# A change to a kernel

A Trainium2 kernel in Tile for eight cores. Each change is traced through the code before it is run; then its result is given, and at the end why.

## The inputs

From the reference program:

~~~python
D_MODEL = 4096
BATCH = 1
SEQ = 256
DEPTH = 1
GRID_W = 64
CTX_LEN = 256
HEAD_DIM = 128
D_ATT = D_MODEL // 2
N_Q_HEADS = D_ATT // HEAD_DIM
N_KV_HEADS = N_Q_HEADS // 4
Q_PER_KV = N_Q_HEADS // N_KV_HEADS
D_KV = N_KV_HEADS * HEAD_DIM
D_LRU = D_MODEL // 2
LRU_BLOCKS = 16
LRU_BLOCK_DIM = D_LRU // LRU_BLOCKS
CONV_WIDTH = 4
CONV_PAD = (2, 1)
LRU_C = 8.0
ROPE_THETA = 10000.0
Q_BLOCK = 128
D_MIX = D_ATT + D_LRU
D_IN = D_ATT + 2 * D_KV + D_ATT + D_LRU + D_LRU
SPLITS = (D_ATT, D_ATT + D_KV, D_ATT + 2 * D_KV, 2 * D_ATT + 2 * D_KV, 2 * D_ATT + 2 * D_KV + D_LRU)
EPS = 1e-6
kernel_name = "hymba_rglru_gqa_dit_layer"
_drawn_inputs = setup_float32
def setup_float32(seed: int = 0) -> dict:
    key = jax.random.key(0)
    ks = jax.random.split(key, 20)
    f32 = jnp.float32
    nrm = lambda k, shape, s: jax.random.normal(k, shape, f32) * s
    a0 = jax.random.uniform(ks[16], (DEPTH, 2, D_LRU), f32, 0.9, 0.999)
    a_base = a0 ** (1.0 / LRU_C)
    lam = jnp.log(a_base) - jnp.log1p(-a_base)
    return {
        "x": nrm(ks[0], (BATCH, SEQ, D_MODEL), 1.0),
        "c": nrm(ks[1], (BATCH, D_MODEL), 1.0),
        "ctx": nrm(ks[2], (BATCH, CTX_LEN, D_MODEL), 1.0),
        "c_ctx": nrm(ks[3], (D_MODEL,), 1.0),
        "w_ada": nrm(ks[4], (DEPTH, D_MODEL, 3 * D_MODEL), D_MODEL ** -0.5),
        "b_ada": nrm(ks[5], (DEPTH, 3 * D_MODEL), 0.01),
        "norm_w": 1.0 + nrm(ks[6], (DEPTH, D_MODEL), 0.01),
        "w_in": nrm(ks[7], (DEPTH, D_MODEL, D_IN), D_MODEL ** -0.5),
        "q_norm_w": 1.0 + nrm(ks[8], (DEPTH, HEAD_DIM), 0.01),
        "k_norm_w": 1.0 + nrm(ks[9], (DEPTH, HEAD_DIM), 0.01),
        "conv_w": nrm(ks[10], (DEPTH, CONV_WIDTH, D_LRU), CONV_WIDTH ** -0.5),
        "conv_b": nrm(ks[11], (DEPTH, D_LRU), 0.01),
        "lru_wa": nrm(ks[12], (DEPTH, 2, LRU_BLOCKS, LRU_BLOCK_DIM, LRU_BLOCK_DIM), LRU_BLOCK_DIM ** -0.5),
        "lru_ba": nrm(ks[13], (DEPTH, 2, D_LRU), 0.01),
        "lru_wx": nrm(ks[14], (DEPTH, 2, LRU_BLOCKS, LRU_BLOCK_DIM, LRU_BLOCK_DIM), LRU_BLOCK_DIM ** -0.5),
        "lru_bx": nrm(ks[15], (DEPTH, 2, D_LRU), 0.01),
        "lru_lambda": lam,
        "out_norm_att": 1.0 + nrm(ks[17], (DEPTH, D_ATT), 0.01),
        "out_norm_lru": 1.0 + nrm(ks[18], (DEPTH, D_LRU), 0.01),
        "w_out": nrm(ks[19], (DEPTH, D_MIX, D_MODEL), D_MIX ** -0.5),
    }
def setup_float32(seed=0):
    import zlib
    import numpy as np
    out = dict(_drawn_inputs(seed))
    spreads = {}
    factors = {'b_ada': 4.221,
     'norm_w': 8.0,
     'q_norm_w': 8.0,
     'k_norm_w': 8.0,
     'conv_b': 8.0,
     'lru_ba': 64.0,
     'lru_bx': 64.0,
     'out_norm_att': 63.911,
     'out_norm_lru': 63.83}
    for name, (base, spread) in spreads.items():
        noise = np.random.default_rng([zlib.crc32(name.encode()), seed]).standard_normal(out[name].shape)
        drawn = base * np.exp(spread * noise) if base else spread * noise
        out[name] = __import__('jax').numpy.asarray(drawn.astype(out[name].dtype))
    for name, factor in factors.items():
        out[name] = (out[name] * factor).astype(out[name].dtype)
    return out
def setup_inputs():
    return {k: jnp.asarray(v).astype(jnp.bfloat16) for k, v in setup_float32(0).items()}
~~~

## The kernel

This version passes the check below. Parts that the changes do not touch are left out, as marked.

~~~python
import numpy as np
import ml_dtypes
import concourse.bass as bass
from concourse import mybir
from concourse.libnrt import PhysicalAddress, TRN2_NUM_CORES_PER_NODE
from concourse.kernels.custom_comms.operand import DstId, remote_transfer
from concourse.kernels.custom_comms.subchip_allgather import plan
BF = mybir.dt.bfloat16
F32 = mybir.dt.float32
ALU = mybir.AluOpType
ACT = mybir.ActivationFunctionType
AX = mybir.AxisListType
GROUP = [list(range(8))]
MESH = ("core_a", "core_b", "hbm")
def input_shard_spec():
    return {
        "conv_w": (None, None, MESH),
        "conv_b": (None, MESH),
# ... lines 19 to 27 left out
def rope_consts():
    d = np.arange(128)
    f = 10000.0 ** (-(d % 32) / 32.0)
    tok = np.arange(256)
    pos = np.where(d[:, None] < 64, (tok // 64)[None, :], (tok % 64)[None, :])
    ang = pos * f[:, None]
    cs = np.concatenate([np.cos(ang), np.sin(ang)], axis=1).astype(np.float32)
    rot = np.zeros((128, 128), np.float32)
    for m in range(128):
        if (m % 64) < 32:
            rot[m + 32, m] = -1.0
        else:
            rot[m - 32, m] = 1.0
    return cs, rot
def kernel(tc, ins, outs):
    nc = tc.nc
    cs_np, rot_np = rope_consts()
    ident_d = nc.inline_tensor(np.eye(128).astype(ml_dtypes.bfloat16), name="ident_d")
    cs_d = nc.inline_tensor(cs_np, name="cs_d")
# ... lines 47 to 53 stand in the diff
            tc.manual_schedule(engines={mybir.EngineType.PE, mybir.EngineType.SP}):
        loads = []
        def big(out, in_, depth=3):
            i = nc.sync.dma_start(out=out, in_=in_)
            if len(loads) >= depth:
                tc.add_manual_dep(i.ins, loads[-depth].ins.name, SYNC, reason="throttle")
            loads.append(i)
            return i
        wada_t, win_t, wo = {}, {}, {}
        def load_wada(h, q, kind):
            t = sb.tile([128, 8, 256], BF, name="wada", tag="w4", bufs=18)
            big(t[:], w_ada[q * 1024:(q + 1) * 1024, :].rearrange("(k p) c -> p k c", p=128)
                [:, :, bass.ds(pid * 256 + kind * 4096 + h * 2048, 256)])
            wada_t[h, q, kind] = t
        COLS = {"kv": (2048, 128), "q": (0, 256), "xl": (5120, 256), "ga": (3072, 256), "gl": (7168, 256)}
        kv_off = 2048 + (pid % 2) * 512 + (pid // 2) * 128
        w_in_v = w_in.rearrange("(h k p) c -> h p k c", h=2, p=128)
        def load_win(h, names):
            for n in names:
                for g in range(2):
                    off, wd = COLS[n]
                    t = sb.tile([128, 8, wd], BF, name=f"win_{n}{h}{g}", tag="wkv" if wd == 128 else "w4",
                                bufs=4 if wd == 128 else 18)
                    win_t[n, h, g] = t
                    big(t[:], w_in_v[h][:, 8 * g:8 * g + 8, bass.ds(kv_off if n == "kv" else pid * wd + off, wd)])
        def load_wo(c, i):
            t = sb.tile([128, 8, 256], BF, name="wo", tag="w4", bufs=18)
            big(t[:], w_out[i * 1024:(i + 1) * 1024, :].rearrange("(k p) c -> p k c", p=128)[:, :, c * 256:(c + 1) * 256])
            wo[c, i] = t
        xs = sb.tile([128, 4, 512], BF, name="xs", tag="xs")
        for s in range(2):
            for h in range(2):
                src = ins["x" if s == 0 else "ctx"][0].rearrange("(t p) d -> p t d", p=128)
                nc.sync.dma_start(out=xs[:, 2 * s:2 * s + 2, h * 256:(h + 1) * 256],
                                  in_=src[:, :, bass.ds(pid * 256 + h * 2048, 256)])
        crow = sb.tile([64, 128], BF, name="crow")
        nc.scalar.dma_start(out=crow[0:32, :], in_=ins["c"][0].rearrange("(r p) -> r p", p=128))
        nc.scalar.dma_start(out=crow[32:64, :], in_=ins["c_ctx"].rearrange("(r p) -> r p", p=128))
        ident = sb.tile([128, 128], BF, name="ident")
        nc.scalar.dma_start(out=ident[:], in_=ident_d[:])
# ... lines 94 to 113 stand in the diff
        nc.vector.memset(onesf[:], 1.0)
        pw = sb.tile([128, 4], F32, name="pw")
# ... lines 116 to 124 stand in the diff
                cc.remote_dma_broadcast_einops(dst, src, remote_sem=recv, repeat="R p f -> S p R f")
                cc.wait_inc(recv, 16, acquire=[dst])
        def pair_gather(dst, src, stream):
            with tc.collective(replica_groups=GROUP, shared_outs=[dst[:]], sems=2, stream=stream) as cc:
                arrived, passed = cc.sems
                told = cc.remote_sem_update_broadcast(passed).ins
                n = TRN2_NUM_CORES_PER_NODE if plan(2, 0) == plan(2, 1) else 4 * TRN2_NUM_CORES_PER_NODE
                for arm in tc.SwitchCoreId([mybir.EngineType.Pool], n=n):
                    me = plan(2, arm.node_id_4 & 1)[arm.pa.phys]
                    sends = []
                    for w in me.writes:
                        pa = PhysicalAddress.from_phys(w.dst)
                        sends.append(remote_transfer(
                            dst_ids=[DstId(rid=pa.rid, pnc=pa.pnc)], dma_engine_mask=w.engines,
                            remote_sem=arrived.sem, src=src, dst=dst[:, me.rank]))
                    cc.remote_dma_fused(sends)
                cc.wait_inc(arrived, 16, acquire=[dst[:]])
                cc.wait_inc(passed, told.remote_sem_inc(), acquire=[dst[:]])
        def rsqrt(out, in_, scale, eps, n, nm):
            m = sb.tile([128, n], F32, name="ms_" + nm)
            nc.vector.tensor_scalar(out=m[:], in0=in_, scalar1=scale, scalar2=eps, op0=ALU.mult, op1=ALU.add)
            nc.gpsimd.tensor_tensor(out=out, in0=m[:], in1=pw[:, 0:n], op=ALU.pow)
        def split(hi, lo, src):
            nc.vector.tensor_copy(out=hi, in_=src)
            nc.vector.tensor_tensor(out=lo, in0=src, in1=hi, op=ALU.subtract)
        ssq = sb.tile([128, 4], F32, name="ssq")
        junk = sb.tile([128, 512], F32, name="junk", tag="dk")
        for t in range(4):
            nc.scalar.activation(out=junk[:], in_=xs[:, t], func=ACT.Square, accum_out=ssq[:, t:t + 1])
        ssq_all = sb.tile([128, 8, 4], F32, name="ssq_all")
        gather(ssq_all[:], ssq[:], "ssq")
        pt = ps.tile([128, 64], BF, name="pt", tag="m", bufs=2)
        nc.tensor.transpose(pt[:], crow[:], ident[0:64, 0:64])
# ... lines 158 to 160 left out
        nc.scalar.activation(out=cth[:], in_=cT[:], func=ACT.Tanh, scale=0.5)
        nc.vector.scalar_tensor_tensor(out=cth[:], in0=cth[:], scalar=1.0, in1=cT[:], op0=ALU.add, op1=ALU.mult)
# ... lines 163 to 165 left out
        nc.vector.tensor_scalar(out=sch, in0=cv, scalar1=0.5, scalar2=None, op0=ALU.mult)
        nc.vector.scalar_tensor_tensor(out=sc[:, :, 2:4].rearrange("p k s -> p s k"), in0=cv, scalar=0.5, in1=sch,
                                       op0=ALU.mult, op1=ALU.subtract)
# ... lines 169 to 171 left out
        rsqrt(rs[:], ssum[:], 1.0 / 4096, 1e-6, 4, "x")
        rhi = sb.tile([128, 4], BF, name="rhi")
        rlo = sb.tile([128, 4], F32, name="rlo")
        split(rhi[:], rlo[:], rs[:])
        drs = sb.tile([128, 4, 2, 128], BF, name="drs")
        for t in range(4):
            nc.vector.tensor_scalar(out=drs[:, t, 0], in0=ident[:], scalar1=rs[:, t:t + 1], scalar2=None, op0=ALU.mult)
            nc.vector.tensor_scalar(out=drs[:, t, 1], in0=ident[:], scalar1=rlo[:, t:t + 1], scalar2=None, op0=ALU.mult)
        xT = sb.tile([128, 4, 512], F32, name="xT", tag="x8")
        def transpose_x(js):
            for j in js:
                px = ps.tile([128, 512], F32, name="px", tag=("ga", "gl")[j % 2])
                for t in range(4):
                    for e in range(2):
                        nc.tensor.matmul(px[:, t * 128:(t + 1) * 128], lhsT=xs[:, t, j * 128:(j + 1) * 128],
                                         rhs=drs[:, t, e], start=t == 0 and e == 0, stop=e == 1, skip_group_check=True)
                nc.scalar.copy(out=xT[:, j], in_=px[:])
        pr = sb.tile([128, 48], F32, name="pr")
        spn = sb.tile([128, 4], F32, name="spn")
        bg = sb.tile([128, 8], F32, name="bg")
        nh = sb.tile([128, 4], F32, name="nh")
        cwd = sb.tile([128, 8, 128], BF, name="cwd")
        def params():
            pt2 = ps.tile([128, 48], BF, name="pt2", tag="m", bufs=2)
            nc.tensor.transpose(pt2[:, 0:N_PRM], prm[0:N_PRM, :], ident[0:N_PRM, 0:N_PRM])
            nc.vector.tensor_copy(out=pr[:, 0:N_PRM], in_=pt2[:, 0:N_PRM])
        def derived_params():
            lam = pr[:, R_LM:R_LM + 4]
            sp1 = sb.tile([128, 4], F32, name="sp1")
            nc.scalar.activation(out=sp1[:], in_=lam, func=ACT.Abs)
            nc.scalar.activation(out=sp1[:], in_=sp1[:], func=ACT.Exp, scale=-1.0)
            nc.scalar.activation(out=sp1[:], in_=sp1[:], func=ACT.Ln, bias=1.0)
            sp4 = sb.tile([128, 4], F32, name="sp4")
            nc.vector.tensor_scalar(out=sp4[:], in0=lam, scalar1=-1.0, scalar2=0.0, op0=ALU.mult, op1=ALU.max)
            nc.vector.tensor_tensor(out=spn[:], in0=sp1[:], in1=sp4[:], op=ALU.add)
            nc.vector.tensor_scalar(out=spn[:], in0=spn[:], scalar1=-4.0, scalar2=None, op0=ALU.mult)
            nc.vector.tensor_scalar(out=bg[:], in0=pr[:, R_BA:R_BA + 8], scalar1=0.5, scalar2=None, op0=ALU.mult)
            nc.vector.tensor_scalar(out=nh[:], in0=pr[:, R_NA:R_NA + 4], scalar1=0.5, scalar2=None, op0=ALU.mult)
            for i in range(8):
                nc.gpsimd.tensor_scalar(out=cwd[:, i], in0=ident[:], scalar1=pr[:, R_CW + i:R_CW + i + 1], scalar2=1.0,
                                        op0=ALU.mult, op1=ALU.mult)
        hT = {}
        def modulate(h, hooks={}):
            pm = ps.tile([128, 2, 2, 4], F32, name="pm", tag="m", bufs=2)
            first = True
            for q in range(4):
                for kind in range(2):
                    wt = wada_t[h, q, kind]
                    for k in range(8):
                        for jj in range(2):
                            nc.tensor.matmul(pm[:, kind, jj, :], lhsT=wt[:, k, jj * 128:(jj + 1) * 128],
                                             rhs=sc[:, q * 8 + k, :], start=first, stop=(q == 3 and k == 7),
                                             skip_group_check=True)
                            first = False
                if q in hooks:
                    hooks[q]()
            mb = sb.tile([128, 2, 2, 2], F32, name=f"mb{h}")
# ... lines 229 to 240 stand in the diff
                for s in range(2):
                    o, i = hs[:, jj * 512 + s * 256:jj * 512 + s * 256 + 256], xT[:, 2 * h + jj, s * 256:s * 256 + 256]
                    if s == 0:
                        nc.vector.tensor_scalar(out=o, in0=i, scalar1=ma[:, jj, s:s + 1], scalar2=mb[:, 0, jj, s:s + 1],
                                                op0=ALU.mult, op1=ALU.add)
                    else:
                        nc.scalar.activation(out=o, in_=i, func=ACT.Identity, scale=ma[:, jj, s:s + 1],
                                             bias=mb[:, 0, jj, s:s + 1])
            hT[h] = sb.tile([128, 8, 1032], BF, name=f"hT{h}", tag=f"hT{h}")[:, :, 0:1024]
            gather(hT[h], hs[:], f"h{h}")
# ... lines 251 to 266 stand in the diff
                                             rhs=mv[:, 0:256], start=st and b == 0, stop=sp, skip_group_check=True)
        L = ("gl", "ga")
        modulate(0, {1: params, 2: lambda: transpose_x((0, 1))})
        load_win(0, ("xl", "kv", "q"))
        transpose_x((2, 3))
        derived_params()
# ... lines 273 to 281 stand in the diff
        rot = sb.tile([128, 128], BF, name="rot")
        nc.sync.dma_start(out=rot[:], in_=rot_d[:])
        lw = sb.tile([128, 2, 4, 128], BF, name="lw")
        nc.sync.dma_start(out=lw[:, 0], in_=ins["lru_wa"][0].rearrange("d b i j -> i (d b) j"))
# ... lines 286 to 326 stand in the diff
            ti = sb.tile([128, 512], BF, name="ti", tag="ti", bufs=2)
            nc.scalar.activation(out=ti[:], in_=zx[:], func=ACT.Tanh, scale=0.5, bias=bg[:, 4 + i:5 + i])
            nc.scalar.activation(out=a[:], in_=a[:], func=ACT.Exp, scale=spn[:, i:i + 1], bias=spn[:, i:i + 1])
            g = sb.tile([128, 512], BF, name=f"lg{i}")
            nc.vector.scalar_tensor_tensor(out=g[:], in0=ti[:], scalar=1.0, in1=src, op0=ALU.add, op1=ALU.mult)
# ... lines 332 to 435 stand in the diff
            nc.vector.tensor_scalar(out=nb[:], in0=mx[:], scalar1=sq[:, i:i + 1], scalar2=-1.0, op0=ALU.mult, op1=ALU.mult)
            P = sb.tile([128, 512], BF, name="P", tag="P", bufs=4)
            sm = sb.tile([128, 1], F32, name="sm", tag="sm", bufs=4)
            nc.scalar.activation(out=P[:], in_=pS[i][:], func=ACT.Exp, scale=sq[:, i:i + 1], bias=nb[:], accum_out=sm[:])
            rc = sb.tile([128, 1], F32, name="rc", tag="rc", bufs=4)
# ... lines 441 to 446 stand in the diff
            hd, t = i // 2, i % 2
# ... lines 448 to 472 stand in the diff
                    nc.tensor.matmul(pss[:, t:t + 1], lhsT=sq_b[:, b, t * 128:(t + 1) * 128], rhs=ones[:, 0:1],
                                     start=b == 0, stop=b == 1)
            nc.vector.tensor_copy(out=pay[:, 256:258], in_=pss[:])
            al = mix_all[:, 0 if name == "l" else 1]
            gather(al, pay[:], "mix" + name)
            tot = sb.tile([128, 2], F32, name="tot_" + name)
            nc.vector.reduce_sum(out=tot[:], in_=al[:, :, 256:258].rearrange("p r t -> p t r"), axis=AX.X)
# ... lines 480 to 496 stand in the diff
                for j in range(4):
                    nc.tensor.matmul(pg[:, j], lhsT=wg[q][:, k, j * 128:(j + 1) * 128], rhs=sc[:, q * 4 + k, 0::2],
                                     start=(q == 0 and k == 0 and j == 0), stop=(q == 7 and k == 3), skip_group_check=True)
        gcol = sb.tile([128, 4], F32, name="gcol")
        nc.vector.tensor_tensor(out=gcol[:], in0=pg[:, :, 0], in1=pr[:, R_GT:R_GT + 4], op=ALU.add)
        nc.vector.tensor_tensor(out=gcol[:], in0=gcol[:], in1=pg[:, :, 1], op=ALU.add)
        dg = sb.tile([128, 4, 128], F32, name="dg", tag="dk")
        for j in range(4):
            nc.vector.tensor_scalar(out=dg[:, j], in0=identf[:], scalar1=gcol[:, j:j + 1], scalar2=None, op0=ALU.mult)
        pgb = ps.tile([128, 512], F32, name="pgb", tag="m", bufs=2)
        for j in range(4):
            nc.tensor.matmul(pgb[:, j * 128:(j + 1) * 128], lhsT=onesf[:], rhs=dg[:, j], start=True, stop=True)
        gate = sb.tile([128, 512], F32, name="gate", tag="lb0")
# ... lines 510 to 536 stand in the diff
                gather(oall, ob[:], f"o{c}{t}")
                nc.sync.dma_start(out=out_v[c, t * 128:(t + 1) * 128], in_=oall)
~~~

## The check

Each version is built for the chip and then run in the instruction-level simulator with its race detector on. The run must end, and the outputs must be finite and agree with the reference within bounds. A version can fail by a data race, a semaphore race, a deadlock, NaN or inf, wrong values, a read of memory that it has not written, or a refusal by the build. The simulator fills memory that was never written with NaN and refuses most reads of bytes that still belong to an earlier tile. Tile gives a tile its slot at its first write; tiles of one tag take their slots in the order in which the code first writes them, while other ready work may be reordered; a deadlock over slots is found when the kernel is built.

## Change 1, to the kernel above

~~~diff
--- before.py
+++ after.py
@@ -47,7 +47,7 @@
     rot_d = nc.inline_tensor(rot_np.astype(ml_dtypes.bfloat16), name="rot_d")
     SYNC = mybir.DependencyInfo(mybir.DependencyClass.Sync, mybir.DependencyReason.DATA)
     pid = nc.sync.partition_id()
-    vpid = nc.vector.partition_id()
+    apid = nc.scalar.partition_id()
     w_in, w_ada, w_out = ins["w_in"][0], ins["w_ada"][0], ins["w_out"][0]
     b_ada = ins["b_ada"][0]
     with tc.sbuf_pool(name="sb", bufs=1) as sb, tc.psum_pool(name="ps", bufs=1) as ps, \
@@ -94,20 +94,23 @@
         prm = sb.tile([48, 128], BF, name="prm")
         R_SH, R_SC, R_GT, R_NW, R_QN, R_KN, R_CW, R_CB = 0, 4, 8, 12, 16, 17, 18, 26
         R_BA, R_BX, R_LM, R_NA, R_NL, N_PRM = 28, 32, 36, 40, 42, 44
-        small = []
-        for h in range(2):
-            for row, src in ((R_SH, b_ada[0:4096]), (R_SC, b_ada[4096:8192]), (R_NW, ins["norm_w"][0])):
-                small.append((prm[row + 2 * h:row + 2 * h + 2, :],
-                              src[bass.ds(pid * 256 + h * 2048, 256)].rearrange("(r p) -> r p", p=128)))
-        small.append((prm[R_GT:R_GT + 4, :], b_ada[bass.ds(pid * 512 + 8192, 512)].rearrange("(r p) -> r p", p=128)))
+        for r in range(2):
+            nc.scalar.dma_start(
+                out=prm[R_SH + 4 * r:R_SH + 4 * r + 4, :],
+                in_=b_ada[0:8192].rearrange("(m y) -> m y", m=4)[:, bass.ds(apid * 256 + r * 128, 128)])
+            nc.scalar.dma_start(
+                out=prm[R_NW + 2 * r:R_NW + 2 * r + 2, :],
+                in_=ins["norm_w"][0].rearrange("(m y) -> m y", m=2)[:, bass.ds(apid * 256 + r * 128, 128)])
+        nc.scalar.dma_start(out=prm[R_GT:R_GT + 4, :],
+                            in_=b_ada[bass.ds(apid * 512 + 8192, 512)].rearrange("(r p) -> r p", p=128))
         for row, key in ((R_QN, "q_norm_w"), (R_KN, "k_norm_w")):
-            small.append((prm[row:row + 1, :], ins[key][:, :]))
-        small.append((prm[R_CW:R_CW + 8, :], ins["conv_w"][0].rearrange("k (b p) -> (k b) p", p=128)))
-        small.append((prm[R_CB:R_CB + 2, :], ins["conv_b"][0].rearrange("(b p) -> b p", p=128)))
+            nc.gpsimd.dma_start(out=prm[row:row + 1, :], in_=ins[key][:, :])
+        nc.gpsimd.dma_start(out=prm[R_CW:R_CW + 8, :], in_=ins["conv_w"][0].rearrange("k (b p) -> (k b) p", p=128))
+        nc.gpsimd.dma_start(out=prm[R_CB:R_CB + 2, :], in_=ins["conv_b"][0].rearrange("(b p) -> b p", p=128))
         for row, key in ((R_BA, "lru_ba"), (R_BX, "lru_bx"), (R_LM, "lru_lambda")):
-            small.append((prm[row:row + 4, :], ins[key][0].rearrange("d (b p) -> (d b) p", p=128)))
+            nc.gpsimd.dma_start(out=prm[row:row + 4, :], in_=ins[key][0].rearrange("d (b p) -> (d b) p", p=128))
         for row, key in ((R_NA, "out_norm_att"), (R_NL, "out_norm_lru")):
-            small.append((prm[row:row + 2, :], ins[key][0].rearrange("(b p) -> b p", p=128)))
+            nc.gpsimd.dma_start(out=prm[row:row + 2, :], in_=ins[key][0].rearrange("(b p) -> b p", p=128))
         ones = sb.tile([128, 128], BF, name="ones")
         nc.vector.memset(ones[:], 1.0)
         onesf = sb.tile([128, 128], F32, name="onesf")
@@ -116,9 +119,6 @@
         nc.vector.memset(pw[:], -0.5)
         for i, (q, kind) in enumerate((q, kind) for q in range(4) for kind in range(2)):
             load_wada(0, q, kind)
-            if i < 4:
-                for o, src in small[4 * i:4 * i + 4]:
-                    nc.sync.dma_start(out=o, in_=src)
         def gather(dst, src, stream):
             with tc.collective(replica_groups=GROUP, shared_outs=[dst], sems=1, stream=stream) as cc:
                 (recv,) = cc.sems
@@ -229,12 +229,12 @@
             for kind in range(2):
                 nc.vector.tensor_tensor(
                     out=mb[:, kind], in0=pm[:, kind, :, 0:2],
-                    in1=pr[:, 4 * kind + 2 * h:4 * kind + 2 * h + 2].unsqueeze(2).to_broadcast([128, 2, 2]), op=ALU.add)
+                    in1=pr[:, 2 * kind + h:8:4].unsqueeze(2).to_broadcast([128, 2, 2]), op=ALU.add)
             nc.vector.tensor_tensor(out=mb[:], in0=mb[:], in1=pm[:, :, :, 2:4], op=ALU.add)
             ma = sb.tile([128, 2, 2], F32, name=f"ma{h}")
             nc.vector.scalar_tensor_tensor(
                 out=ma[:], in0=mb[:, 1], scalar=1.0,
-                in1=pr[:, R_NW + 2 * h:R_NW + 2 * h + 2].unsqueeze(2).to_broadcast([128, 2, 2]),
+                in1=pr[:, R_NW + h:R_NW + 4:2].unsqueeze(2).to_broadcast([128, 2, 2]),
                 op0=ALU.add, op1=ALU.mult)
             hs = sb.tile([128, 1024], BF, name=f"hs{h}", tag="hs")
             for jj in range(2):
@@ -251,16 +251,16 @@
         acc = {n: ps.tile([128, 512], F32, name="a_" + n, tag=n) for n in ("xl0", "xl1", "kv", "q")}
         def project(h, names, ks=range(16)):
             for k in ks:
+                st, sp = h == 0 and k == 0, h == 1 and k == 15
+                mv = hT[h][:, k // 2, (k % 2) * 512:(k % 2) * 512 + 512]
                 for n in names:
-                    wt = win_t[n, h, k // 8]
-                    st, sp = h == 0 and k == 0, h == 1 and k == 15
-                    mv = hT[h][:, k // 2, (k % 2) * 512:(k % 2) * 512 + 512]
+                    wt = win_t[n[:2] if n[:2] == "xl" else n, h, k // 8]
                     if n == "kv":
                         nc.tensor.matmul(acc[n][:], lhsT=wt[:, k % 8, :], rhs=mv, start=st, stop=sp, skip_group_check=True)
-                    elif n == "xl":
-                        for b in range(2):
-                            nc.tensor.matmul(acc[f"xl{b}"][:], lhsT=wt[:, k % 8, b * 128:(b + 1) * 128], rhs=mv,
-                                             start=st, stop=sp, skip_group_check=True)
+                    elif n in ("xl0", "xl1"):
+                        b = int(n[2])
+                        nc.tensor.matmul(acc[n][:], lhsT=wt[:, k % 8, b * 128:(b + 1) * 128], rhs=mv,
+                                         start=st, stop=sp, skip_group_check=True)
                     else:
                         for b in range(2):
                             nc.tensor.matmul(acc[n][:, b * 256:(b + 1) * 256], lhsT=wt[:, k % 8, b * 128:(b + 1) * 128],
@@ -273,9 +273,7 @@
         for q in range(4):
             for kind in range(2):
                 load_wada(1, q, kind)
-        project(0, ("xl",))
-        project(0, ("kv",))
-        project(0, ("q",))
+        project(0, ("kv", "xl0", "xl1"))
         load_win(0, L)
         cs = sb.tile([128, 2, 256], F32, name="cs")
         nc.sync.dma_start(out=cs[:].rearrange("p a t -> p (a t)"), in_=cs_d[:])
@@ -286,41 +284,37 @@
         nc.sync.dma_start(out=lw[:, 1], in_=ins["lru_wx"][0].rearrange("d b i j -> i (d b) j"))
         identf = sb.tile([128, 128], F32, name="identf")
         nc.gpsimd.tensor_copy(out=identf[:], in_=ident[:])
-        modulate(1)
+        modulate(1, {0: lambda: project(0, ("q",), range(0, 6)), 1: lambda: project(0, ("q",), range(6, 11)),
+                     2: lambda: project(0, ("q",), range(11, 16))})
         acc.update({n: ps.tile([128, 512], F32, name="a_" + n, tag=n) for n in L})
         project(0, L)
-        load_win(1, ("xl", "kv", "q"))
-        project(1, ("xl",))
-        load_win(1, L)
+        load_win(1, ("kv", "xl", "q"))
+        project(1, ("kv",))
+        kvs = sb.tile([128, 512], F32, name="kvs")
+        nc.scalar.copy(out=kvs[:], in_=acc["kv"][:])
+        kv2 = sb.tile([128, 2, 512], F32, name="kv2", tag="x8")
+        pair_gather(kv2, kvs[:], "kv")
         xp = sb.tile([128, 2, 2, 260], BF, name="xp")
         nc.gpsimd.memset(xp[:], 0.0)
         u = sb.tile([128, 2, 768], BF, name="u")
-        for b in range(2):
+        a_t, b_t, th, hst = {}, {}, {}, {}
+        qtr = sb.tile([128, 1], F32, name="qtr")
+        nc.vector.memset(qtr[:], 0.25)
+        def lru_pad(b):
             nc.vector.tensor_copy(out=xp[:, b, :, 2:258], in_=acc[f"xl{b}"][:].rearrange("p (s t) -> p s t", s=2))
-        project(1, ("kv",), range(0, 8))
-        for b in range(2):
+        def lru_conv(b):
             pc = ps.tile([128, 2, 256], F32, name="pc", tag="m", bufs=2)
             for k in range(4):
                 nc.tensor.matmul(pc[:], lhsT=cwd[:, k * 2 + b], rhs=xp[:, b, :, k:k + 256], start=k == 0, stop=k == 3)
             cb = pr[:, R_CB + b:R_CB + b + 1]
             nc.scalar.activation(out=u[:, b, 256:768], in_=pc[:].rearrange("p s t -> p (s t)"), func=ACT.Identity, bias=cb)
             nc.vector.tensor_copy(out=u[:, b, 0:256], in_=u[:, b, 512:768])
-        project(1, ("kv",), range(8, 16))
-        kvs = sb.tile([128, 512], F32, name="kvs")
-        nc.scalar.copy(out=kvs[:], in_=acc["kv"][:])
-        kv2 = sb.tile([128, 2, 512], F32, name="kv2", tag="x8")
-        pair_gather(kv2, kvs[:], "kv")
-        for q in range(4):
-            wg = sb.tile([128, 8, 512], BF, name="wg", tag="w8", bufs=4) if False else None
-        a_t, b_t, th, hst = {}, {}, {}, {}
-        qtr = sb.tile([128, 1], F32, name="qtr")
-        nc.vector.memset(qtr[:], 0.25)
         def lru_gates(b, d):
             src = u[:, b, 0:512] if d == 0 else u[:, b, 256:768]
             i = d * 2 + b
             za = ps.tile([128, 512], F32, name="za", tag="xl0")
             nc.tensor.matmul(za[:], lhsT=lw[:, 0, i], rhs=src, start=True, stop=True)
-            zx = ps.tile([128, 512], F32, name="zx", tag="xl1")
+            zx = ps.tile([128, 512], F32, name="zx", tag="kv")
             nc.tensor.matmul(zx[:], lhsT=lw[:, 1, i], rhs=src, start=True, stop=True)
             a = sb.tile([128, 512], F32, name=f"la{i}", tag=f"la{i}")
             nc.scalar.activation(out=a[:], in_=za[:], func=ACT.Tanh, scale=0.5, bias=bg[:, i:i + 1])
@@ -332,104 +326,111 @@
             a2 = sb.tile([128, 512], F32, name=f"lb{i}", tag=f"lb{i}")
             nc.gpsimd.tensor_tensor(out=a2[:], in0=a[:], in1=a[:], op=ALU.mult)
             a_t[b, d], b_t[b, d], th[b, d] = a, g, a2
-        def lru_scan(b, d):
-            m = th[b, d]
-            nc.scalar.activation(out=m[:], in_=th[b, d][:], func=ACT.Sqrt, scale=-0.25, bias=qtr[:, 0:1])
-            nc.vector.tensor_tensor(out=m[:], in0=m[:], in1=b_t[b, d][:], op=ALU.mult)
-            hh = a_t[b, d]
-            v = slice(None) if d == 0 else slice(None, None, -1)
-            nc.vector.tensor_tensor_scan(out=hh[:, v], data0=a_t[b, d][:, v], data1=m[:, v], initial=0.0,
-                                         op0=ALU.mult, op1=ALU.add)
-            hst[b, d] = hh
+        def lru_scans(b):
+            for d in range(2):
+                m = th[b, d]
+                nc.scalar.activation(out=m[:], in_=th[b, d][:], func=ACT.Sqrt, scale=-0.25, bias=qtr[:, 0:1])
+            for d in range(2):
+                m = th[b, d]
+                nc.vector.tensor_tensor(out=m[:], in0=m[:], in1=b_t[b, d][:], op=ALU.mult)
+                hh = a_t[b, d]
+                v = slice(None) if d == 0 else slice(None, None, -1)
+                nc.vector.tensor_tensor_scan(out=hh[:, v], data0=a_t[b, d][:, v], data1=m[:, v], initial=0.0,
+                                             op0=ALU.mult, op1=ALU.add)
+                hst[b, d] = hh
+        project(1, ("xl0",))
+        load_win(1, L)
+        lru_pad(0)
+        project(1, ("q",), range(0, 10))
+        lru_conv(0)
+        kraw = kv2[:, 0]
+        ksq = sb.tile([128, 512], F32, name="ksq", tag="qt2")
+        nc.scalar.activation(out=ksq[:], in_=kraw, func=ACT.Square)
+        vraw = sb.tile([128, 512], BF, name="vraw")
+        nc.scalar.copy(out=vraw[:], in_=kv2[:, 1])
+        project(1, ("q",), range(10, 16))
         lru_gates(0, 0)
-        project(1, ("q",), range(0, 8))
+        pks = ps.tile([128, 4], F32, name="pks", tag="m", bufs=2)
+        for i in range(4):
+            nc.tensor.matmul(pks[:, i:i + 1], lhsT=ksq[:, i * 128:(i + 1) * 128], rhs=onesf[:, 0:1], start=True, stop=True)
+        rk = sb.tile([128, 4], F32, name="rk")
+        rsqrt(rk[:], pks[:], 1.0 / 128, 1e-6, 4, "k")
+        dk = sb.tile([128, 4, 128], F32, name="dk", tag="dk")
+        for i in range(4):
+            nc.vector.tensor_scalar(out=dk[:, i], in0=identf[:], scalar1=rk[:, i:i + 1], scalar2=None, op0=ALU.mult)
+        project(1, ("xl1",), range(0, 6))
         lru_gates(0, 1)
-        project(1, ("q",), range(8, 16))
-        lru_gates(1, 0)
-        project(1, L, range(0, 2))
-        lru_gates(1, 1)
-        for b in range(2):
-            for d in range(2):
-                lru_scan(b, d)
+        pv = ps.tile([128, 4, 128], BF, name="pv", tag="m", bufs=2)
+        for i in range(4):
+            nc.tensor.transpose(pv[:, i], vraw[:, i * 128:(i + 1) * 128], ident[:])
+        vt = sb.tile([128, 4, 128], BF, name="vt")
+        nc.scalar.copy(out=vt[:], in_=pv[:])
         qw = sb.tile([128, 512], F32, name="qw")
-        nc.vector.tensor_scalar(out=qw[:], in0=acc["q"][:], scalar1=pr[:, R_QN:R_QN + 1], scalar2=None, op0=ALU.mult)
+        nc.scalar.activation(out=qw[:], in_=acc["q"][:], func=ACT.Identity, scale=pr[:, R_QN:R_QN + 1])
         qsq = sb.tile([128, 512], BF, name="qsq")
         nc.scalar.activation(out=qsq[:], in_=acc["q"][:], func=ACT.Square)
         qb = sb.tile([128, 2, 512], BF, name="qb")
         split(qb[:, 0], qb[:, 1], qw[:])
-        project(1, L, range(2, 6))
+        qt1 = qw[:].rearrange("p (h t) -> p h t", h=2)
+        nc.gpsimd.tensor_tensor(out=qt1, in0=qt1, in1=cs[:, 0].unsqueeze(1).to_broadcast([128, 2, 256]), op=ALU.mult)
+        project(1, ("xl1",), range(6, 16))
+        lru_pad(1)
+        prk = ps.tile([128, 512], F32, name="prk", tag="m", bufs=2)
+        for i in range(4):
+            nc.tensor.matmul(prk[:, i * 128:(i + 1) * 128], lhsT=onesf[:], rhs=dk[:, i], start=True, stop=True)
+        kn = sb.tile([128, 512], F32, name="kn", tag="kn")
+        nc.vector.scalar_tensor_tensor(out=kn[:], in0=prk[:], scalar=pr[:, R_KN:R_KN + 1], in1=kraw,
+                                       op0=ALU.mult, op1=ALU.mult)
+        kb = sb.tile([128, 2, 256], BF, name="kb")
+        split(kb[:, 0], kb[:, 1], kn[:, 0:256])
+        project(1, L, range(0, 1))
+        prot = ps.tile([128, 512], F32, name="prot", tag="q")
+        for e in range(2):
+            nc.tensor.matmul(prot[:], lhsT=rot[:], rhs=qb[:, e], start=e == 0, stop=e == 1)
         pqs = ps.tile([128, 4], F32, name="pqs", tag="m", bufs=2)
         for i in range(4):
             nc.tensor.matmul(pqs[:, i:i + 1], lhsT=qsq[:, i * 128:(i + 1) * 128], rhs=ones[:, 0:1], start=True, stop=True)
         sq = sb.tile([128, 4], F32, name="sq")
         rsqrt(sq[:], pqs[:], 1.0, 128e-6, 4, "q")
-        prot = ps.tile([128, 512], F32, name="prot", tag="q")
-        for e in range(2):
-            nc.tensor.matmul(prot[:], lhsT=rot[:], rhs=qb[:, e], start=e == 0, stop=e == 1)
-        qt1 = qw[:].rearrange("p (h t) -> p h t", h=2)
-        nc.gpsimd.tensor_tensor(out=qt1, in0=qw[:].rearrange("p (h t) -> p h t", h=2),
-                                in1=cs[:, 0].unsqueeze(1).to_broadcast([128, 2, 256]), op=ALU.mult)
+        lru_conv(1)
         qt2 = sb.tile([128, 2, 256], F32, name="qt2", tag="qt2")
         nc.vector.tensor_tensor(out=qt2[:], in0=prot[:].rearrange("p (h t) -> p h t", h=2),
                                 in1=cs[:, 1].unsqueeze(1).to_broadcast([128, 2, 256]), op=ALU.mult)
         nc.vector.tensor_tensor(out=qt1, in0=qt1, in1=qt2[:], op=ALU.add)
         qT = sb.tile([128, 2, 512], BF, name="qT")
         split(qT[:, 0], qT[:, 1], qw[:])
-        kraw = kv2[:, 0]
-        ksq = sb.tile([128, 512], F32, name="ksq", tag="qt2")
-        nc.scalar.activation(out=ksq[:], in_=kraw, func=ACT.Square)
-        vraw = sb.tile([128, 512], BF, name="vraw")
-        nc.scalar.copy(out=vraw[:], in_=kv2[:, 1])
-        pks = ps.tile([128, 4], F32, name="pks", tag="m", bufs=2)
-        for i in range(4):
-            nc.tensor.matmul(pks[:, i:i + 1], lhsT=ksq[:, i * 128:(i + 1) * 128], rhs=onesf[:, 0:1], start=True, stop=True)
-        rk = sb.tile([128, 4], F32, name="rk")
-        rsqrt(rk[:], pks[:], 1.0 / 128, 1e-6, 4, "k")
-        dk = sb.tile([128, 4, 128], F32, name="dk", tag="dk")
-        for i in range(4):
-            nc.vector.tensor_scalar(out=dk[:, i], in0=identf[:], scalar1=rk[:, i:i + 1], scalar2=None, op0=ALU.mult)
-        project(1, L, range(6, 10))
-        pv = ps.tile([128, 4, 128], BF, name="pv", tag="m", bufs=2)
-        for i in range(4):
-            nc.tensor.transpose(pv[:, i], vraw[:, i * 128:(i + 1) * 128], ident[:])
-        vt = sb.tile([128, 4, 128], BF, name="vt")
-        nc.scalar.copy(out=vt[:], in_=pv[:])
-        prk = ps.tile([128, 512], F32, name="prk", tag="kv")
-        for i in range(4):
-            nc.tensor.matmul(prk[:, i * 128:(i + 1) * 128], lhsT=onesf[:], rhs=dk[:, i], start=True, stop=True)
-        kn = sb.tile([128, 512], F32, name="kn", tag="kn")
-        nc.vector.scalar_tensor_tensor(out=kn[:], in0=prk[:], scalar=pr[:, R_KN:R_KN + 1], in1=kraw,
-                                       op0=ALU.mult, op1=ALU.mult)
-        kb = sb.tile([128, 2, 256], BF, name="kb")
-        split(kb[:, 0], kb[:, 1], kn[:, 0:256])
-        project(1, L, range(10, 14))
-        prk2 = ps.tile([128, 256], F32, name="prk2", tag="kv")
+        project(1, L, range(1, 3))
+        prk2 = ps.tile([128, 256], F32, name="prk2", tag="m", bufs=2)
         for e in range(2):
             nc.tensor.matmul(prk2[:], lhsT=rot[:], rhs=kb[:, e], start=e == 0, stop=e == 1)
         kt1 = kn[:, 0:256]
-        nc.vector.tensor_tensor(out=kt1, in0=kt1, in1=cs[:, 0], op=ALU.mult)
+        nc.gpsimd.tensor_tensor(out=kt1, in0=kt1, in1=cs[:, 0], op=ALU.mult)
         kt2 = sb.tile([128, 256], F32, name="kt2")
         nc.vector.tensor_tensor(out=kt2[:], in0=prk2[:], in1=cs[:, 1], op=ALU.mult)
         nc.vector.tensor_tensor(out=kt1, in0=kt1, in1=kt2[:], op=ALU.add)
         kT = sb.tile([128, 2, 512], BF, name="kT")
         split(kT[:, 0], kT[:, 1], kn[:])
-        project(1, L, range(14, 16))
+        lru_scans(0)
+        lru_gates(1, 0)
+        project(1, L, range(3, 7))
+        lru_gates(1, 1)
+        project(1, L, range(7, 9))
         wg = []
         for q in range(8):
             t = sb.tile([128, 4, 512], BF, name="wg", tag="w4", bufs=18)
             big(t[:], w_ada[q * 512:(q + 1) * 512, :].rearrange("(k p) c -> p k c", p=128)[:, :, bass.ds(pid * 512 + 8192, 512)])
             wg.append(t)
         for c in range(2):
-            for i in (2, 3, 0, 1):
+            for i in range(4):
                 load_wo(c, i)
         xr = sb.tile([128, 2, 512], BF, name="xr")
         nc.sync.dma_start(out=xr[:], in_=ins["x"][0].rearrange("(t p) d -> p t d", p=128)[:, :, bass.ds(pid * 512, 512)])
         pS, Pb = {}, {}
-        for i in range(4):
-            pS[i] = ps.tile([128, 512], F32, name="pS", tag=("q", "kv", "xl0", "xl1")[i])
+        def scores(i):
+            pS[i] = ps.tile([128, 512], F32, name="pS", tag=("q", "xl1", "kv", "xl0")[i])
             for e, (eq, ek) in enumerate(((0, 0), (0, 1), (1, 0))):
                 nc.tensor.matmul(pS[i][:], lhsT=qT[:, eq, i * 128:(i + 1) * 128], rhs=kT[:, ek], start=e == 0, stop=e == 2)
-        for i in range(4):
+        def softmax(i):
             mx = sb.tile([128, 1], F32, name="mx", tag="mx", bufs=4)
             nc.vector.reduce_max(out=mx[:], in_=pS[i][:], axis=AX.X)
             nb = sb.tile([128, 1], F32, name="nb", tag="nb", bufs=4)
@@ -441,6 +442,12 @@
             nc.vector.reciprocal(out=rc[:], in_=sm[:])
             nc.vector.tensor_scalar(out=P[:], in0=P[:], scalar1=rc[:], scalar2=None, op0=ALU.mult)
             Pb[i] = P
+        for i in range(4):
+            scores(i)
+            softmax(i)
+            if i % 2:
+                project(1, L, range(8 + 2 * i - 1, 8 + 2 * i + 1) if i == 1 else range(11, 16))
+        lru_scans(1)
         PT = sb.tile([128, 2, 4, 256], BF, name="PT", tag="xs")
         po = ps.tile([128, 2, 256], F32, name="po", tag="q")
         for i in range(4):
@@ -448,25 +455,25 @@
             pP = ps.tile([128, 4, 128], BF, name="pP", tag="m", bufs=2)
             for k in range(4):
                 nc.tensor.transpose(pP[:, k], Pb[i][:, k * 128:(k + 1) * 128], ident[:])
-            nc.vector.tensor_copy(out=PT[:, hd, :, t * 128:(t + 1) * 128], in_=pP[:])
+            (nc.vector.tensor_copy if i % 2 else nc.scalar.copy)(out=PT[:, hd, :, t * 128:(t + 1) * 128], in_=pP[:])
             if t == 1 and hd == 1:
                 for h2 in range(2):
                     for k in range(4):
                         nc.tensor.matmul(po[:, h2], lhsT=vt[:, k], rhs=PT[:, h2, k], start=k == 0, stop=k == 3)
-        def silu_gate(name, col):
+        def silu_gate(name):
             o = sb.tile([128, 2, 256], F32, name="sg_" + name)
             t = sb.tile([128, 512], F32, name="st_" + name, tag="qt2")
             nc.scalar.activation(out=t[:], in_=acc[name][:], func=ACT.Tanh, scale=0.5)
             nc.vector.scalar_tensor_tensor(out=o[:].rearrange("p b t -> p (b t)"), in0=t[:], scalar=1.0,
                                            in1=acc[name][:], op0=ALU.add, op1=ALU.mult)
-            nc.gpsimd.tensor_tensor(out=o[:], in0=o[:], in1=nh[:, col:col + 2].unsqueeze(2).to_broadcast([128, 2, 256]),
-                                    op=ALU.mult)
             return o
         mix_all = sb.tile([128, 2, 8, 258], F32, name="mix_all", tag="hT0")
-        def finish_mix(val, sq_b, gate, name):
+        def finish_mix(val, sq_b, gate, name, col):
             pay = sb.tile([128, 258], F32, name="pay_" + name)
-            nc.vector.tensor_tensor(out=pay[:, 0:256].bitcast(BF).rearrange("p (b t) -> p b t", b=2), in0=val, in1=gate[:],
-                                    op=ALU.mult)
+            mix = pay[:, 0:256].bitcast(BF).rearrange("p (b t) -> p b t", b=2)
+            for b in range(2):
+                nc.vector.scalar_tensor_tensor(out=mix[:, b], in0=val[:, b], scalar=nh[:, col + b:col + b + 1],
+                                               in1=gate[:, b], op0=ALU.mult, op1=ALU.mult)
             pss = ps.tile([128, 2], F32, name="pss", tag="m", bufs=2)
             for t in range(2):
                 for b in range(2):
@@ -480,17 +487,17 @@
             r = sb.tile([128, 2], F32, name="rs_" + name)
             rsqrt(r[:], tot[:], 1.0 / 2048, 1e-6, 2, name)
             return al[:, :, 0:256].bitcast(BF), r
-        gl = silu_gate("gl", 2)
+        ga = silu_gate("ga")
+        asq = sb.tile([128, 2, 256], BF, name="asq")
+        nc.scalar.activation(out=asq[:], in_=po[:], func=ACT.Square)
+        a_all, rs_a = finish_mix(po[:], asq, ga, "a", 0)
+        gl = silu_gate("gl")
         lru = sb.tile([128, 2, 256], F32, name="lru")
         for b in range(2):
             nc.vector.tensor_tensor(out=lru[:, b], in0=hst[b, 0][:, 256:512], in1=hst[b, 1][:, 0:256], op=ALU.add)
         lsq = sb.tile([128, 2, 256], BF, name="lsq")
         nc.scalar.activation(out=lsq[:], in_=lru[:], func=ACT.Square)
-        l_all, rs_l = finish_mix(lru[:], lsq, gl, "l")
-        ga = silu_gate("ga", 0)
-        asq = sb.tile([128, 2, 256], BF, name="asq")
-        nc.scalar.activation(out=asq[:], in_=po[:], func=ACT.Square)
-        a_all, rs_a = finish_mix(po[:], asq, ga, "a")
+        l_all, rs_l = finish_mix(lru[:], lsq, gl, "l", 2)
         pg = ps.tile([128, 4, 2], F32, name="pg", tag="m", bufs=2)
         for q in range(8):
             for k in range(4):
@@ -510,27 +517,29 @@
         nc.scalar.copy(out=gate[:], in_=pgb[:])
         o_all = sb.tile([128, 4, 8, 256], BF, name="o_all", tag="hT1")
         out_v = outs[0][0].rearrange("t (r c d) -> c t r d", r=8, c=2)
-        pl = [ps.tile([128, 2, 256], F32, name=f"pl{c}", tag=("gl", "ga")[c]) for c in range(2)]
-        pa = [ps.tile([128, 2, 256], F32, name=f"pa{c}", tag=("kv", "xl0")[c]) for c in range(2)]
         def out_mm(dst, al, c, t, base):
             for r in range(8):
                 for b in range(2):
                     k = base + r * 2 + b
-                    nc.tensor.matmul(dst[:, t], lhsT=al[:, r, b * 256 + t * 128:b * 256 + (t + 1) * 128],
-                                     rhs=wo[c, k // 8][:, k % 8, :], start=(t == 0 and r == 0 and b == 0),
+                    nc.tensor.matmul(dst[:], lhsT=al[:, r, b * 256 + t * 128:b * 256 + (t + 1) * 128],
+                                     rhs=wo[c, k // 8][:, k % 8, :], start=(r == 0 and b == 0),
                                      stop=(r == 7 and b == 1), skip_group_check=True)
+        tags = iter(("gl", "ga", "kv", "xl0", "xl1", "q", "gl", "ga"))
         for c in range(2):
             base_t = sb.tile([128, 2, 256], F32, name=f"base{c}", tag=f"lb{1 + c}")
+            gc = gate[:, c * 256:(c + 1) * 256]
             for t in range(2):
-                out_mm(pl[c], l_all, c, t, 16)
-                nc.vector.scalar_tensor_tensor(out=base_t[:, t], in0=pl[c][:, t], scalar=rs_l[:, t:t + 1],
-                                               in1=gate[:, c * 256:(c + 1) * 256], op0=ALU.mult, op1=ALU.mult)
-                nc.vector.tensor_tensor(out=base_t[:, t], in0=base_t[:, t], in1=xr[:, t, c * 256:(c + 1) * 256], op=ALU.add)
+                pa = ps.tile([128, 256], F32, name="pa", tag=next(tags))
+                out_mm(pa, a_all, c, t, 0)
+                nc.vector.scalar_tensor_tensor(out=base_t[:, t], in0=pa[:], scalar=rs_a[:, t:t + 1], in1=gc,
+                                               op0=ALU.mult, op1=ALU.mult)
+                nc.gpsimd.tensor_tensor(out=base_t[:, t], in0=base_t[:, t], in1=xr[:, t, c * 256:(c + 1) * 256], op=ALU.add)
             for t in range(2):
-                out_mm(pa[c], a_all, c, t, 0)
+                pl = ps.tile([128, 256], F32, name="pl", tag=next(tags))
+                out_mm(pl, l_all, c, t, 16)
                 o1 = sb.tile([128, 256], F32, name="o1", tag="o1", bufs=2)
-                nc.vector.scalar_tensor_tensor(out=o1[:], in0=pa[c][:, t], scalar=rs_a[:, t:t + 1],
-                                               in1=gate[:, c * 256:(c + 1) * 256], op0=ALU.mult, op1=ALU.mult)
+                nc.vector.scalar_tensor_tensor(out=o1[:], in0=pl[:], scalar=rs_l[:, t:t + 1], in1=gc,
+                                               op0=ALU.mult, op1=ALU.mult)
                 ob = sb.tile([128, 256], BF, name=f"ob{c}{t}")
                 nc.vector.tensor_tensor(out=ob[:], in0=o1[:], in1=base_t[:, t], op=ALU.add)
                 oall = o_all[:, c * 2 + t]
~~~

### Trace

1. Hunks in order, without judgement.
 - `vpid` becomes `apid = nc.scalar.partition_id()`.
 - The `prm` loads move from SP to the scalar and gpsimd queues, with a new row order for shift, scale and norm.
 - `modulate` reads strided columns of `pr`.
 - `project` takes "xl0" and "xl1" singly.
 - `project(0, ("q",))` moves into hooks of `modulate(1)`.
 - kv is projected and gathered first. The LRU pieces become functions. `zx` moves from tag xl1 to kv, and `prk`/`prk2` from kv to m.
 - `wg`/`wo` loads come before the last gl/ga projections. `pS` tags are permuted, and scores and softmax interleave.
 - `nh` moves from `silu_gate` into `finish_mix`, and "a" is finished before "l".
 - The output uses eight [128, 256] PSUM tiles, with a gpsimd add.

2. Do the new rows of `prm` hold what is read? `b_ada[0:8192]` with m=4 has y=2048. Row 4r+m holds b_ada[m·2048 + pid·256 + r·128 + p]. m = 0, 1 are shift for h = 0, 1; m = 2, 3 are scale. So column 4·jj + 2·kind + h is the wanted one. `pr[:, 2 * kind + h:8:4]` gives 0,4 for kind 0 h 0 and 3,7 for kind 1 h 1, two columns each. Norm rows are 12+2r+h; `R_NW + h:R_NW + 4:2` gives 12,14 and 13,15. The largest column end is 7·256+128+128 = 2048, in bounds. The gate's end is 7·512+8192+512 = 12288, the length of `b_ada`.

3. Is every row the transpose reads written? It reads `prm[0:N_PRM]`, rows 0–43. Writes cover 0–7, 12–15, 8–11, 16, 17, 18–25, 26–27, 28–39 and 40–43, so there is no hole. The DMAs are plain, neither casting nor transposing, and the Trainium skill's DMA page allows those from the ACT and GpSimd queues. `vpid` has no use in the printed lines. A few unprinted lines remain, but they are declared untouched by the change.

4. Does each accumulation cover k = 0..15 once per half?
 - q in half 0: 0–5, 6–10, 11–15 by the hooks. q in half 1: 0–9, 10–15.
 - xl1 in half 1: 0–5, 6–15. xl0 and kv run whole.
 - gl/ga in half 1: 0; 1–2; 3–6; 7–8; at i=1 `range(9, 11)`; at i=3 `range(11, 16)`. All sixteen appear.
 - `start` is true only at h=0, k=0, and for the two-block tiles only at b=0. By the PSUM page that clears the bank's bits, and block 1 then overwrites. `pm` sits in an m bank, so the q matmuls inside `modulate(1)` cannot clear its bits.
 - The weight key `n[:2] if n[:2] == "xl" else n` gives "xl", "kv", "q", "gl" and "ga", all written by `load_win`.

5. Do the PSUM tags rotate without a cycle on the in-order PE? Six single tags plus two m banks make eight.
 - xl0: acc, four `za`, `pS[3]`, `pl`. `lru_pad(0)` reads acc before `lru_gates(0, 0)`.
 - kv: acc, four `zx`, `pS[2]`, `pl`. `kvs` reads acc first.
 - xl1: acc, `pS[1]`, `pa`. `lru_pad(1)` precedes `scores(1)`.
 - q: acc, `prot`, `pS[0]`, `po`, `pa`. `qw` and `qsq` read acc before `prot`; `qt2` reads `prot`.
 - gl and ga: two `px` each, acc, then `pa`, then `pl` of c=1. Both `silu_gate` calls are written before the first `pa`.
 - m: pt, pm, pt2, pm, pc, pks, pv, prk, pqs, pc, prk2, pP×4, pss×2, pg, pgb. With two slots, `prk` waits on `pks`, read by `rsqrt`; `pqs` waits on `pv`, read into `vt`; `pc(1)` waits on `prk`, read into `kn`; `prk2` waits on `pqs`. None of these readers needs a later matmul.

6. Can the weight slots deadlock, since `load_wo` is now written ahead of `project(1, L, range(11, 16))`? Tag w4 has 18 slots. First writes: wada0 1–8, xl/q 9–12, wada1 13–20, gl/ga half 0 21–24, xl/q half 1 25–28, gl/ga half 1 29–32, wg 33–40, wo 41–48. In release order:
 - Load 19 needs tile 1, freed by `modulate(0)`.
 - Load 29 needs 11, q of half 0, freed inside `modulate(1)`.
 - Load 47 needs 29 (gl, k 0–7), freed by `range(7, 9)`.
 - Load 48 needs 30 (gl, k 8–15), freed only by `range(11, 16)`, which is later in code.
 
 SP therefore stalls at 48, with `xr` behind it. The PE on its way there needs `rot`, `lw`, `cs` and tiles 25–32, all issued earlier on SP, and nothing from `wg`, `wo` or `xr`. The gl/ga matmuls at k 11–15 use tiles 30 and 32, loaded long before. The wait is one-way, so it ends. The throttle only points at earlier loads. Tag wkv has four slots for four tiles.

7. Are reused SBUF tags sound? qt2: `ksq`, `qt2`, `st_ga`, `st_gl`; `ksq` is read by `pks` matmuls that precede `qt2` in code. dk: `junk`, `dk`, `dg`; `prk` reads `dk` well before. x8: `kv2` replaces `xT`, and a peer's kv needs the h1 gather, which needs this core's `hs` and so its last `xT` reads. hT0: `mix_all` follows `project(0, L)`, and both gathers stay inside `tc.collective` with `shared_outs`; index 1 for "a" and 0 for "l" are unchanged. lb0–lb2 become gate and bases after both `lru_scans`.

8. Do the moved values keep their meaning? `qb` is split from `qw` before the in-place gpsimd multiply by the cosine; `prot` uses `qb`, and `qT` is split after the add. Likewise `kb` is split before `kt1` is scaled. `lru_scans(0)` follows both gates of block 0, and `lru_scans(1)` both of block 1. `th`, `b_t` and `a_t` are written under those keys. `lru_conv(b)` writes all of `u[:, b]` before its gates read it.

9. Are the new operands legal? The gpsimd operations on `kt1` and `base_t` touch SBUF only, so the PSUM page's ban does not bite. `qw` on ScalarE takes a [128,1] scale, as the ScalarE page permits. `finish_mix` has one PSUM tensor, `po`, beside the SBUF gate; `kn` has `prk` beside `kraw`. Columns `col + b` are 0,1 for "a" and 2,3 for "l", matching NA and NL in `nh`. The product is the same up to rounding order. `out_mm` starts each new tile at r=0, b=0; `a_all` uses base 0 and `l_all` base 16, as before, with `rs_a` and `rs_l` matched.

10. No fault stands. The riskiest new access is load 48 into the slot of gl's last half-1 weights, written before their last reader. It is closed by the PE reaching `project(1, L, ... range(11, 16))` with nothing owed by the stalled SP. The forecast is that the version passes, with some residue for a scheduler refusal over that forward wait.

Verdict before the run: it passes the check (chance of passing: 86 in 100).

### Result

The version passed the check.

## Why change 1 passed

A near version read memory that it had not written, or went out of bounds:

~~~text
concourse.bass_interp.WorkerFailure: Worker process crashed during simulation: 2 (exit code 1), 3 (exit code 1), 4 (exit code 1), 5 (exit code 1), 6 (exit code 1), 7 (exit code 1), 8 (exit code 1)
Worker 2 raised ValueError: prm_116: access pattern [[256, 4], [1, 256]] at element offset 0, with 2-byte elements, spans bytes [0, 512) of each partition, counted from the tensor's first byte there, but the tensor's bytes there are [0, 256). On trn2 a run past the end does not wrap into the next partition: it lands on whatever is allocated after the tensor in the same one. Keep the access inside the tensor, or allocate one tensor that covers the whole range
[cut]
~~~

From that version to this one:

~~~diff
--- before.py
+++ after.py
@@ -95,10 +95,11 @@
         R_SH, R_SC, R_GT, R_NW, R_QN, R_KN, R_CW, R_CB = 0, 4, 8, 12, 16, 17, 18, 26
         R_BA, R_BX, R_LM, R_NA, R_NL, N_PRM = 28, 32, 36, 40, 42, 44
-        nc.scalar.dma_start(
-            out=prm[R_SH:R_SH + 8, :].rearrange("(m r) p -> m r p", r=2),
-            in_=b_ada[0:8192].rearrange("(m y) -> m y", m=4)[:, bass.ds(apid * 256, 256)].rearrange("m (r p) -> m r p", p=128))
-        nc.scalar.dma_start(
-            out=prm[R_NW:R_NW + 4, :].rearrange("(m r) p -> m r p", r=2),
-            in_=ins["norm_w"][0].rearrange("(m y) -> m y", m=2)[:, bass.ds(apid * 256, 256)].rearrange("m (r p) -> m r p", p=128))
+        for r in range(2):
+            nc.scalar.dma_start(
+                out=prm[R_SH + 4 * r:R_SH + 4 * r + 4, :],
+                in_=b_ada[0:8192].rearrange("(m y) -> m y", m=4)[:, bass.ds(apid * 256 + r * 128, 128)])
+            nc.scalar.dma_start(
+                out=prm[R_NW + 2 * r:R_NW + 2 * r + 2, :],
+                in_=ins["norm_w"][0].rearrange("(m y) -> m y", m=2)[:, bass.ds(apid * 256 + r * 128, 128)])
         nc.scalar.dma_start(out=prm[R_GT:R_GT + 4, :],
                             in_=b_ada[bass.ds(apid * 512 + 8192, 512)].rearrange("(r p) -> r p", p=128))
@@ -229,10 +230,10 @@
                 nc.vector.tensor_tensor(
                     out=mb[:, kind], in0=pm[:, kind, :, 0:2],
-                    in1=pr[:, 4 * kind + 2 * h:4 * kind + 2 * h + 2].unsqueeze(2).to_broadcast([128, 2, 2]), op=ALU.add)
+                    in1=pr[:, 2 * kind + h:8:4].unsqueeze(2).to_broadcast([128, 2, 2]), op=ALU.add)
             nc.vector.tensor_tensor(out=mb[:], in0=mb[:], in1=pm[:, :, :, 2:4], op=ALU.add)
             ma = sb.tile([128, 2, 2], F32, name=f"ma{h}")
             nc.vector.scalar_tensor_tensor(
                 out=ma[:], in0=mb[:, 1], scalar=1.0,
-                in1=pr[:, R_NW + 2 * h:R_NW + 2 * h + 2].unsqueeze(2).to_broadcast([128, 2, 2]),
+                in1=pr[:, R_NW + h:R_NW + 4:2].unsqueeze(2).to_broadcast([128, 2, 2]),
                 op0=ALU.add, op1=ALU.mult)
             hs = sb.tile([128, 1024], BF, name=f"hs{h}", tag="hs")
~~~

The version passed. The delicate place is the destination of the `prm` loads. `prm` is `[48, 128]` in BF, so each partition holds 256 bytes. The near version wrote `prm[R_SH:R_SH + 8, :].rearrange("(m r) p -> m r p", r=2)`. Its r axis moves to the next partition in a dimension that is not the leading one. The message prints `[[256, 4], [1, 256]]`: four starts two rows apart, each with a run of 256 elements, 512 bytes against the tensor's 256. The skill page on DMA states the rule: partitions come from dim 0 only, and a later step, or a run past the row's end, stays in that partition and lands on other bytes.

This version loops over r and writes `prm[R_SH + 4 * r:R_SH + 4 * r + 4, :]`: four partitions, one 128-element run each. The norm rows are handled likewise with two. Rows therefore become r-major, and `pr[:, 2 * kind + h:8:4]` and `pr[:, R_NW + h:R_NW + 4:2]` read them so: column 4·jj + 2·kind + h, and 12 + 2·jj + h. The message comes from the 8-row load (four starts); the norm load of the near version has the same form, and its own refusal is not run.

On a chip. No chip run of this version is shown, and a pass in the simulator leaves that open.

The trace in hindsight. The forecast was right. Step 2 proves the row order and source bounds, with 2048 and 12288 correct, but no step tests the destination's partition axis; step 3 says only "The DMAs are plain".

Step 6 is false where it says "Load 48 needs 30 (gl, k 8–15), freed only by `range(11, 16)`". With slots taken from a free pool, load 48 needs 30 tiles released; `project(1, L, range(7, 9))` uses k=7, so tiles 29 and 31 end there beside 1–28: thirty. Its "Load 29 needs 11" fails likewise: tiles 13 and 14 end in `modulate(1)` before q's k=7. So load 48 waits for nothing later than `range(7, 9)`, which is written before the loads, and step 6's stall of SP until `range(11, 16)` falls with it. Step 10's riskiest access repeats the error.

The pass settles the residue about a scheduler refusal.

To carry over. When small DMA loads into an SBUF tile are merged or split, check that only dim 0 of the destination moves between partitions and that each run fits one row, then recompute the column index of every later reader for the new row order.
